# A change to a kernel

A Trainium2 kernel in Tile for eight cores. Each change is traced through the code before it is run; then its result is given, and at the end why.

## The inputs

From the reference program:

~~~python
D_MODEL = 1024
BATCH = 1
SEQ = 1024
DEPTH = 1
DEC_BATCH = 1
DEC_SEQ = 1024
PAST_LEN = 128
F_WIDTH = D_MODEL
F_GROUPS = 4
F_GROUP_DIM = F_WIDTH // F_GROUPS
H_WIDTH = D_MODEL
H_ORDER = 2
N_DIR = 2
SHORT_CONV = 3
FILT_EMB = 33
FILT_BANDS = (FILT_EMB - 1) // 2
FILT_HIDDEN = 64
N_BRANCH = 2
RMS_EPS = 1e-6
DECAY_TARGET = 1e-2
FAST_DECAY_PCT = 0.3
SLOW_DECAY_PCT = 1.5
PROJ_COLS = 2 * F_WIDTH + (H_ORDER + 1) * H_WIDTH + H_WIDTH + N_BRANCH * D_MODEL
kernel_name = "fourier_hyena_gated_encoder"
_drawn_inputs = setup_float32
def setup_float32(seed: int = 0) -> dict:
    key = jax.random.key(0)
    ks = jax.random.split(key, 20)
    f32 = jnp.float32
    nrm = lambda k, shape, s: jax.random.normal(k, shape, f32) * s
    base_decay = jnp.abs(jnp.linspace(math.log(DECAY_TARGET) / FAST_DECAY_PCT,
                                      math.log(DECAY_TARGET) / SLOW_DECAY_PCT,
                                      H_WIDTH, dtype=f32))
    decay = jnp.broadcast_to(base_decay, (DEPTH, N_DIR, H_ORDER, H_WIDTH))
    decay = decay + nrm(ks[11], (DEPTH, N_DIR, H_ORDER, H_WIDTH), 0.1)
    return {
        "x_prompt": nrm(ks[0], (BATCH, SEQ, D_MODEL), 1.0),
        "x_sample": nrm(ks[1], (DEC_BATCH, DEC_SEQ, D_MODEL), 1.0),
        "g_pre": 1.0 + nrm(ks[2], (DEPTH, D_MODEL), 0.02),
        "w_in": nrm(ks[3], (DEPTH, D_MODEL, PROJ_COLS), D_MODEL ** -0.5),
        "w_short": nrm(ks[4], (DEPTH, SHORT_CONV, 3 * H_WIDTH), SHORT_CONV ** -0.5),
        "filt_w1": nrm(ks[5], (DEPTH, FILT_EMB, FILT_HIDDEN), FILT_EMB ** -0.5),
        "filt_b1": nrm(ks[6], (DEPTH, FILT_HIDDEN), 0.1),
        "filt_freq1": 1.0 + nrm(ks[7], (DEPTH, FILT_HIDDEN), 0.05),
        "filt_w2": nrm(ks[8], (DEPTH, FILT_HIDDEN, FILT_HIDDEN), FILT_HIDDEN ** -0.5),
        "filt_b2": nrm(ks[9], (DEPTH, FILT_HIDDEN), 0.1),
        "filt_freq2": 1.0 + nrm(ks[10], (DEPTH, FILT_HIDDEN), 0.05),
        "filt_w3": nrm(ks[12], (DEPTH, FILT_HIDDEN, N_DIR * H_ORDER * H_WIDTH),
                       FILT_HIDDEN ** -0.5),
        "filt_decay": decay,
        "hyena_d": nrm(ks[13], (DEPTH, H_ORDER, H_WIDTH), 0.1),
        "w_fourier_out": nrm(ks[14], (DEPTH, F_WIDTH, D_MODEL), F_WIDTH ** -0.5),
        "w_hyena_out": nrm(ks[15], (DEPTH, H_WIDTH, D_MODEL), H_WIDTH ** -0.5),
        "b_merge": nrm(ks[16], (DEPTH, N_BRANCH * D_MODEL), 0.01),
        "w_out": nrm(ks[17], (DEPTH, D_MODEL, D_MODEL), D_MODEL ** -0.5),
        "g_post": 1.0 + nrm(ks[18], (DEPTH, D_MODEL), 0.02),
    }
def setup_float32(seed=0):
    import zlib
    import numpy as np
    out = dict(_drawn_inputs(seed))
    spreads = {}
    factors = {'w_short': 4.295,
     'filt_w1': 6.69,
     'filt_b1': 8.0,
     'filt_freq1': 8.0,
     'filt_w2': 6.327,
     'filt_b2': 8.0,
     'filt_freq2': 8.0,
     'filt_w3': 6.168,
     'filt_decay': 8.0,
     'hyena_d': 3.872,
     'w_hyena_out': 4.272,
     'b_merge': 8.0,
     'g_post': 12.266,
     'w_fourier_out': 3.627}
    for name, (base, spread) in spreads.items():
        noise = np.random.default_rng([zlib.crc32(name.encode()), seed]).standard_normal(out[name].shape)
        drawn = base * np.exp(spread * noise) if base else spread * noise
        out[name] = __import__('jax').numpy.asarray(drawn.astype(out[name].dtype))
    for name, factor in factors.items():
        out[name] = (out[name] * factor).astype(out[name].dtype)
    return out
def setup_inputs():
    return {k: jnp.asarray(v).astype(jnp.bfloat16) for k, v in setup_float32(0).items()}
~~~

## The kernel

This version passes the check below.

~~~python
import math
from contextlib import ExitStack
import ml_dtypes
import numpy as np
import concourse.bass as bass
from concourse import mybir
from concourse.kernels.custom_comms.mesh import tile_mesh_alltoall_device
from concourse.libnrt import CoreAddress, get_dma_mask_from_physical
from concourse.replica_groups import logical_to_physical_core_id
BF = mybir.dt.bfloat16
F32 = mybir.dt.float32
U16 = mybir.dt.uint16
ALU = mybir.AluOpType
ACTF = mybir.ActivationFunctionType
GROUPS = [list(range(8))]
NP_BF = ml_dtypes.bfloat16
L = 1024
MAGIC = float(1.5 * 2**23)
def input_shard_spec():
    rows = (None, ("core_a", "core_b", "hbm"), None)
    return {"x_prompt": rows, "x_sample": rows}
def _tiles(a):
    return a.reshape(-1, 128, a.shape[1]).transpose(1, 0, 2).reshape(128, -1)
def _constants():
    w0 = 2 * math.pi / L
    p = np.arange(128)
    n = np.arange(256)
    q = np.arange(256)
    Ce = np.cos(w0 * np.outer(n, 2 * q))
    Co = np.cos(w0 * np.outer(n, 2 * q + 1))
    Se = np.sin(w0 * np.outer(n, 2 * q))
    So = np.sin(w0 * np.outer(n, 2 * q + 1))
    So[0] = np.sin(math.pi * (2 * q + 1) / 2)
    k = np.concatenate([2 * q, 2 * q + 1])
    FC = np.cos(w0 * np.outer(n + 0.5, k))
    FS = np.sin(w0 * np.outer(n + 0.5, k))
    FS[:, 0] = (-1.0) ** n
    w = np.full(512, 1.0 / 512)
    w[0] = 1.0 / 1024
    IC = (FC * w).T
    IS = (FS * w).T
    c = {}
    c["kb"] = np.concatenate([_tiles(m) for m in (Ce, Co, Se, So)], axis=1)
    c["fcs"] = np.concatenate([_tiles(FC), _tiles(FS)], axis=1)
    c["ics"] = np.concatenate([_tiles(IC), _tiles(IS)], axis=1)
    t = np.arange(L)
    ft = []
    for par in range(2):
        ph = 2 * math.pi * (np.outer(n, 2 * q + par) % L) / L
        fc_, fs_ = np.cos(ph) / 32, np.sin(ph) / 32
        fs_[0] = (-1.0) ** q / 32
        ft += [_tiles(fc_), _tiles(fs_)]
    c["ft"] = np.concatenate(ft, axis=1)
    m = np.arange(256)
    four = []
    for half in range(2):
        kk = half * 64 + np.arange(64)
        pd = 2 * math.pi * (np.outer(m, kk) % 256) / 256
        cd = np.concatenate([np.cos(pd) / 16, np.sin(pd) / 16], axis=1)
        if half == 0:
            cd[:, 64] = np.cos(math.pi * m) / 16
        ch = np.concatenate([kk, [128 + 64 * half], 256 - kk[:0:-1]])
        pos = {x: i for i, x in enumerate(ch)}
        pm = np.zeros((128, 128))
        sc, sn = np.zeros((128, 128)), np.zeros((128, 128))
        for i, x in enumerate(ch):
            pm[pos[(256 - x) % 256], i] = 1.0
            if x == 128:
                sc[64, i] = 1.0
                continue
            f = min(x, 256 - x) - 64 * half
            sc[f, i] = 1.0
            if x > 0:
                sn[64 + f, i] = -1.0 if x < 128 else 1.0
        sg = np.where(np.arange(128) < (65 if half == 0 else 64), 1.0, -1.0)[:, None]
        four.append(np.concatenate([_tiles(cd), pm, sc, sn, sg], axis=1))
    c["four"] = np.stack(four)
    misc = np.zeros((128, 134))
    misc[:, 0] = (-1.0) ** p
    misc[:, 1:5] = ((-1.0) ** t[:512] / 32).reshape(4, 128).T
    misc[0, 5] = 1.0 / 32
    misc[:, 6:] = np.eye(128)
    c["misc"] = misc
    c["altrow"] = ((-1.0) ** q).reshape(1, 256)
    out = {key: np.ascontiguousarray(v.astype(NP_BF)) for key, v in c.items()}
    def feat(pos):
        bands = np.linspace(np.float32(1e-4), np.float32(15), 16, dtype=np.float32).astype(np.float64)
        ang = (2.0 * math.pi * pos / L)[:, None] * bands[None]
        z = np.concatenate([(pos / (L - 1))[:, None], np.cos(ang), -np.sin(ang)], axis=1)
        return z.T
    nn = np.concatenate([np.arange(-1, 257), np.arange(511, 769)]).astype(np.float64)
    out["z2"] = np.ascontiguousarray(np.concatenate([feat(nn), feat(1024 - nn)], axis=0).astype(np.float32))
    tt = np.zeros((128, 20), np.float32)
    for i in range(2):
        r = 128 * i + p
        for v, ps in enumerate((r, r - 1, 512 - r, 511 - r, 512 + r, 511 + r, 1024 - r, 1023 - r)):
            tt[:, v * 2 + i] = -ps / (L - 1.0)
    for v, ps in enumerate((256, 255, 768, 767)):
        tt[:, 16 + v] = -ps / (L - 1.0)
    out["tt"] = tt
    return out
def _gather_to_rank0(tc, cc, every, mine, sems):
    n = len(sems)
    w = mine.shape[1] // n
    for arm in tc.SwitchCoreId([mybir.EngineType.Pool], n=256):
        rank = arm.logical % 8
        phys = [logical_to_physical_core_id(arm.logical - rank + i, arm.node_id_4) for i in range(8)]
        masks = [get_dma_mask_from_physical(p, phys[0]) for p in phys]
        dst = CoreAddress.from_physical(phys[0])
        for j, sem in enumerate(sems):
            sl = slice(j * w, j * w + w)
            if rank == 0:
                cc.wait_inc(sem, sum(m.bit_count() for m in masks[1:]), acquire=[every[:, 1:8, sl]])
            else:
                cc.remote_dma(every[:, rank, sl], mine[:, sl], remote_sem=sem, pid=dst.pnc, routing_id=dst.rid, dma_engine_mask=masks[rank])
def kernel(tc, ins, outs):
    nc = tc.nc
    C = {k: nc.inline_tensor(v, name="const_" + k) for k, v in _constants().items()}
    w_in = ins["w_in"][0]
    w_in3 = w_in.rearrange("(k p) c -> p k c", p=128)
    xs = (ins["x_prompt"][0], ins["x_sample"][0])
    V = nc.vector
    TT = nc.vector.tensor_tensor
    with ExitStack() as es:
        P = lambda name, bufs=1: es.enter_context(tc.sbuf_pool(name=name, bufs=bufs))
        one = P("one")
        b16 = P("b16", 2)
        b8 = P("b8", 1)
        b4 = P("b4", 7)
        c4 = P("c4", 6)
        c2 = P("c2", 6)
        f2 = P("f2", 3)
        s2 = P("s2", 8)
        work = P("work", 2)
        ps = es.enter_context(tc.psum_pool(name="ps", bufs=3))
        pf = es.enter_context(tc.psum_pool(name="pf", bufs=3))
        pt = es.enter_context(tc.psum_pool(name="pt", bufs=2))
        def psum():
            return ps.tile([128, 512], F32, name="acc")
        def psumf():
            return pf.tile([128, 512], F32, name="accf")
        def psumt():
            return pt.tile([128, 1024], BF, name="tacc")
        def big(name):
            return b8.tile([128, 4096], BF, name=name, tag="b8")
        def wt(name):
            return b4.tile([128, 8, 256], BF, name=name, tag="b4")
        dma = nc.sync.dma_start
        dma2 = nc.scalar.dma_start
        dma3 = nc.gpsimd.dma_start
        EN = mybir.EngineType
        HEAD = tc.manual_schedule(engines={EN.PE, EN.DVE, EN.Activation, EN.SP})
        HEAD.__enter__()
        ones = one.tile([128, 128], BF, name="ones")
        V.memset(ones[:], 1.0)
        warm = one.tile([1, 2], F32, name="warm")
        V.memset(warm[:], 0.0)
        xown = [f2.tile([128, 1024], BF, name=f"xown{s}", tag="f2") for s in range(2)]
        misc = one.tile([128, 134], BF, name="misc")
        grow = f2.tile([1, 1024], BF, name="grow", tag="mir", bufs=1)
        arow = f2.tile([1, 512], BF, name="arow", tag="fy", bufs=1)
        z2 = c4.tile([66, 516], F32, name="z2", tag="c4")
        w1b = one.tile([66, 128], BF, name="w1b")
        w2b = one.tile([128, 128], BF, name="w2b")
        frow = f2.tile([1, 513], BF, name="frow", tag="fd", bufs=1)[:, 0:512].rearrange("p (i a b) -> p i a b", i=4, a=2)
        w3 = [one.tile([128, 4, 128], BF, name=f"w3{h}") for h in range(2)]
        tt = one.tile([128, 20], F32, name="tt")
        ad = one.tile([128, 4, 128], BF, name="ad")
        ident = misc[:, 6:134]
        onesf = one.tile([128, 128], F32, name="onesf")
        nhalf = one.tile([128, 1], F32, name="nhalf")
        hid = one.tile([128, 643], BF, name="hid")
        V.memset(w1b[:], 0.0)
        V.memset(w2b[:], 0.0)
        V.memset(nhalf[:], -0.5)
        V.memset(onesf[:], 1.0)
        for h in range(2):
            V.memset(w3[h][64 - 64 * h : 128 - 64 * h], 0.0)
        V.memset(hid[:, 516:643], 0.0)
        dma(out=xown[0][:], in_=xs[0])
        dma2(out=misc[:], in_=C["misc"][:, :])
        dma(out=xown[1][:], in_=xs[1])
        nc.scalar.activation(warm[:], warm[:], ACTF.Silu)
        dma2(out=grow[:], in_=ins["g_pre"][0:1, :])
        dma2(out=z2[:], in_=C["z2"][:, :])
        for h in range(2):
            dma2(out=w2b[64 * h : 64 * h + 64, 64 * h : 64 * h + 64], in_=ins["filt_w2"][0])
        for i, nm in enumerate(("filt_freq1", "filt_b1", "filt_b2", "filt_freq2")):
            if i < 2:
                dma3(out=frow[:, i], in_=ins[nm][0:1].unsqueeze(1).to_broadcast([1, 2, 64]))
                dma3(out=w1b[33 * i : 33 * i + 33, 64 * i : 64 * i + 64], in_=ins["filt_w1"][0])
        pid = nc.partition_id()
        half = pid % 2
        wsec = one.tile([128, 5, 8, 128], BF, name="wsec")
        COLS = (2048, 3072, 4096, 5120)
        def load_sec(e):
            dma(out=wsec[:, e], in_=w_in3[:, :, bass.ds(COLS[e] + pid * 128, 128)])
        load_sec(0)
        for i, nm in ((2, "filt_b2"), (3, "filt_freq2")):
            dma(out=frow[:, i], in_=ins[nm][0:1].unsqueeze(1).to_broadcast([1, 2, 64]))
        dcy = ins["filt_decay"][0].rearrange("a b c -> (a b) c")[:, bass.ds(pid * 128, 128)]
        dma(out=arow[:].rearrange("p (f c) -> p f c", f=4), in_=dcy.unsqueeze(0))
        for h in range(2):
            dma(
                out=w3[h][64 * h : 64 * h + 64],
                in_=ins["filt_w3"][0].rearrange("k (f c) -> k f c", c=1024)[:, :, bass.ds(pid * 128, 128)],
            )
        dma(out=tt[:], in_=C["tt"][:, :])
        wsh = one.tile([128, 3, 3], BF, name="wsh")
        def spin(n, acc):
            for i in range(n):
                nc.tensor.matmul(acc[:, 0:128], ones[:], ones[:], start=(i == 0), stop=(i == n - 1))
        spin(20, psumf())
        own = [one.tile([128, 8, 128], BF, name=f"own{s}") for s in range(2)]
        xnT = [b16.tile([128, 8, 8, 128], BF, name=f"xnT{s}", tag="b16") for s in range(2)]
        xg = [c4.tile([128, 8, 128], F32, name=f"xg{s}", tag="c4") for s in range(2)]
        f4 = one.tile([128, 4], F32, name="f4")
        w1f = one.tile([66, 128], F32, name="w1f")
        w2f = one.tile([128, 128], F32, name="w2f")
        ss = [work.tile([128, 1], F32, name="ss") for s in range(2)]
        tps = [psumt() for s in range(2)]
        for s in range(2):
            junk = s2.tile([128, 1024], BF, name="junk", tag="s2")
            nc.scalar.activation(junk[:], xown[s][:], ACTF.Square, scale=1.0 / 32, accum_out=ss[s][:])
            for kk in range(8):
                nc.tensor.transpose(tps[s][:, kk * 128 : kk * 128 + 128], xown[s][:, kk * 128 : kk * 128 + 128], ident)
            if s == 0:
                gacc = psumf()
                for kk in range(8):
                    nc.tensor.matmul(gacc[:, kk : kk + 1], grow[:, kk * 128 : kk * 128 + 128], ones[0:1, 0:1], start=True, stop=True)
                gT = one.tile([128, 8], F32, name="gT")
                V.tensor_scalar(ss[0][:], ss[0][:], 1e-6, None, ALU.add)
                V.tensor_copy(gT[:], gacc[:, 0:8])
        tp3 = [t[:].rearrange("p (k t) -> p k t", k=8) for t in tps]
        nc.scalar.copy(w1f[:], w1b[:])
        for kk in range(8):
            nc.scalar.activation(xg[1][:, kk], tp3[1][:, kk], ACTF.Copy, scale=gT[:, kk : kk + 1])
        def lift(s, h):
            cs = slice(4 * h, 4 * h + 4)
            TT(xg[s][:, cs], tp3[s][:, cs], gT[:, cs].unsqueeze(2).to_broadcast([128, 4, 128]), ALU.mult)
        rstd = [work.tile([128, 1], F32, name="rstd") for s in range(2)]
        diag = [work.tile([128, 128], F32, name="diag") for s in range(2)]
        def power(s):
            if s == 1:
                V.tensor_scalar(ss[s][:], ss[s][:], 1e-6, None, ALU.add)
            nc.gpsimd.tensor_tensor(rstd[s][:], ss[s][:], nhalf[:], ALU.pow)
        def factor(s):
            V.tensor_scalar(diag[s][:], ident, rstd[s][:], None, ALU.mult)
            bc = psumf()
            nc.tensor.matmul(bc[:, 0:128], onesf[:], diag[s][:], start=True, stop=True)
            return bc
        def scale(s, bc, cs):
            return TT(own[s][:, cs], xg[s][:, cs], bc[:, 0:128].unsqueeze(1).to_broadcast([128, cs.stop - cs.start, 128]), ALU.mult)
        h1 = c4.tile([128, 516], F32, name="h1", tag="c4")
        SC = 6.2831850
        def layer(w, x):
            ps_ = [psum() for b in range(2)]
            for b in range(2):
                nc.tensor.matmul(ps_[b][:, :258], w[:], x[:, 258 * b : 258 * b + 258], start=True, stop=True)
            return ps_
        def wave(ps_, f, f0, out):
            us = [c2.tile([128, 258], F32, name="u", tag="c2") for b in range(2)]
            rnd = [c2.tile([128, 258], F32, name="rnd", tag="c2") for b in range(2)]
            for b in range(2):
                V.tensor_scalar(us[b][:], ps_[b][:, :258], f4[:, f : f + 1], f4[:, f0 : f0 + 1], ALU.add, ALU.mult)
            for b in range(2):
                V.tensor_scalar(rnd[b][:], us[b][:], MAGIC, MAGIC, ALU.add, ALU.subtract)
            for b in range(2):
                TT(us[b][:], us[b][:], rnd[b][:], ALU.subtract)
                nc.scalar.activation(out[:, 258 * b : 258 * b + 258], us[b][:], ACTF.Sin, scale=SC)
        power(0)
        lift(0, 0)
        bc0 = factor(0)
        lift(0, 1)
        power(1)
        facc = psumf()
        for i in range(4):
            nc.tensor.matmul(facc[:, i : i + 1], frow[:, i].rearrange("p a b -> p (a b)"), ones[0:1, 0:1], start=True, stop=True)
        scale(0, bc0, slice(0, 4))
        V.tensor_copy(f4[:], facc[:, 0:4])
        V.tensor_scalar(f4[:, 0:4:3], f4[:, 0:4:3], 1.0 / (2 * math.pi), None, ALU.mult)
        l1 = layer(w1f, z2)
        aacc = psum()
        nc.tensor.matmul(aacc[:], ones[0:1, :], arow[:], start=True, stop=True)
        nc.scalar.activation(ad[:].rearrange("p f c -> p (f c)"), aacc[:], ACTF.Abs)
        nc.scalar.copy(w2f[:], w2b[:])
        bc1 = factor(1)
        wave(l1, 1, 0, h1)
        scale(0, bc0, slice(4, 8))
        scale(1, bc1, slice(0, 4))
        V.tensor_copy(wsec[0:1, 1, 0, 0:1], own[1][0:1, 3, 0:1])
        spin(18, pt.tile([128, 512], F32, name="tacc"))
        wave(layer(w2f, h1), 2, 3, hid)
        scale(1, bc1, slice(4, 8))
        for rows, c0 in ((slice(0, 64), 0), (slice(64, 128), 259), (slice(0, 64), 258), (slice(64, 128), 1)):
            V.memset(hid[rows, c0 : c0 + 1], 0.0)
        ttx = one.tile([128, 20], F32, name="ttx")
        V.scalar_tensor_tensor(ttx[:], hid[:, 496:516], 0.0, tt[:], ALU.mult, ALU.add)
        kb = c4.tile([128, 4, 2, 256], BF, name="kb", tag="c4")
        fcs = one.tile([128, 2, 2, 512], BF, name="fcs")
        ics = one.tile([128, 2, 4, 256], BF, name="ics")
        dcol = one.tile([128, 2], BF, name="dcol")
        bm = one.tile([128, 16], BF, name="bm")
        altrow = one.tile([128, 256], BF, name="altrow")
        nc.gpsimd.memset(altrow[:], 0.0)
        for ap in (wsec[0:1, 2, 0, 0:1], wsec[0:1, 3, 0, 0:1], kb[0:1, 0, 0, 0:1], fcs[0:1, 0, 0, 0:1], ics[0:1, 0, 0, 0:1], bm[0:1, 0:1], dcol[0:1, 0:1], altrow[0:1, 0:1], wsh[0:1, 0, 0:1]):
            V.tensor_copy(ap, own[1][0:1, 7, 0:1])
        HEAD.__exit__(None, None, None)
        load_sec(1)
        PARTS = ((0, 0, 4), (0, 4, 8), (1, 0, 8))
        with tc.collective(replica_groups=GROUPS, shared_outs=[xnT[0][:], xnT[1][:]], sems=3) as cc:
            for (s, k0, k1), sem in zip(PARTS, cc.sems):
                cc.remote_dma_broadcast_einops(
                    xnT[s][:].rearrange("p r k t -> p r (k t)")[:, :, k0 * 128 : k1 * 128],
                    own[s][:, k0:k1].rearrange("p k t -> p (k t)"),
                    remote_sem=sem,
                    repeat="R p f -> S p R f",
                )
            for (s, k0, k1), sem in zip(PARTS, cc.sems):
                cc.wait_inc(sem, 16, acquire=[xnT[s][:, :, k0:k1]])
        with nc.allow_non_contiguous_dma(reason="small"):
            dma(out=wsh[:], in_=ins["w_short"][0].rearrange("k (s c) -> c k s", c=1024)[bass.ds(pid * 128, 128)])
            dma(out=dcol[:], in_=ins["hyena_d"][0].rearrange("o c -> c o")[bass.ds(pid * 128, 128)])
        dma(out=kb[:].rearrange("p a b c -> p (a b c)"), in_=C["kb"][:, :])
        dma(out=altrow[0:1], in_=C["altrow"][:, :])
        load_sec(2)
        load_sec(3)
        dma(out=fcs[:].rearrange("p a b c -> p (a b c)"), in_=C["fcs"][:, :])
        dma(out=ics[:].rearrange("p a b c -> p (a b c)"), in_=C["ics"][:, :])
        with nc.allow_non_contiguous_dma(reason="small"):
            dma(out=bm[:], in_=ins["b_merge"][0].rearrange("(k p) -> p k", p=128))
        def inproj(sec, s, hf):
            acc = pre.pop((sec, s, hf), None)
            k0 = 4 if acc else 0
            acc = acc or psumf()
            for kk in range(k0, 8):
                mm_ = nc.tensor.matmul(acc[:], wsec[:, sec, kk], xnT[s][:, 4 * hf : 4 * hf + 4, kk], start=(kk == 0), stop=(kk == 7))
                first_mm.setdefault((sec, s, hf), mm_)
            return acc
        pps, first_mm, pre = {}, {}, {}
        def prefill(sec, hf):
            acc = pre[sec, 0, hf] = psumf()
            for kk in range(4):
                nc.tensor.matmul(acc[:], wsec[:, sec, kk], xnT[0][:, 4 * hf : 4 * hf + 4, kk], start=(kk == 0), stop=False)
        def hv_steps(sec, s, after=None):
            pp = f2.tile([128, 1026], BF, name="pp", tag="pp", bufs=3)
            nc.gpsimd.memset(pp[:, 0:1], 0.0)
            nc.gpsimd.memset(pp[:, 1025:1026], 0.0)
            pps[sec, s] = pp
            for hf in range(2):
                acc = inproj(sec, s, hf)
                with tc.issue_after(after[hf]) if after and after[hf] is not None else ExitStack():
                    (V.tensor_copy if sec < 2 and s == 0 else nc.scalar.copy)(pp[:, 1 + hf * 512 : 513 + hf * 512], acc[:])
                yield
        def hv_in(sec, s):
            for _ in hv_steps(sec, s):
                pass
        def hv(sec, s):
            if (sec, s) not in pps:
                hv_in(sec, s)
            pp = pps[sec, s]
            t1 = s2.tile([128, 1024], BF, name=f"hv{sec}{s}", tag="s2")
            nc.scalar.activation(t1[:], pp[:, 1:1025], ACTF.Copy, scale=wshf[:, 1, sec : sec + 1])
            for tap, o in ((0, 0), (2, 2)):
                a0 = f2.tile([128, 1024], BF, name="a0", tag="f2")
                V.tensor_scalar(a0[:], pp[:, o : o + 1024], wshf[:, tap, sec : sec + 1], None, ALU.mult)
                TT(t1[:], t1[:], a0[:], ALU.add)
            return t1
        def gate_in(s):
            hgs = f2.tile([128, 1024], BF, name="hgs", tag="hgs", bufs=2)
            for hf in range(2):
                acc = inproj(3, s, hf)
                nc.scalar.activation(hgs[:, hf * 512 : hf * 512 + 512], acc[:], ACTF.Silu)
            return hgs
        hold = ExitStack()
        w3f = [t[:].rearrange("p f c -> p (f c)") for t in w3]
        adf = ad[:].rearrange("p f c -> p (f c)")
        asc, desc = 0, 1
        VAR = ((asc, 0, 1), (asc, 1, 0), (desc, 0, 259), (desc, 1, 260), (asc, 0, 259), (asc, 1, 258), (desc, 0, 1), (desc, 1, 2))
        Hb = big("H")
        H = Hb[:].rearrange("p (v i c) -> p v i c", v=8, i=2)
        def steps():
            for sec in range(2):
                yield from hv_steps(sec, 0, ((None, hts[1].ins), (hts[2].ins, hts[4].ins if len(hts) > 4 else None))[sec])
        hts = []
        v0 = steps()
        PEONLY = tc.manual_schedule(engines={mybir.EngineType.PE})
        PEONLY.__enter__()
        prefill(0, 0)
        prefill(0, 1)
        for v in range(8):
            rows, d_, c0 = VAR[v]
            ev = work.tile([128, 2, 256], BF, name="ev", bufs=3)
            pp = psum()
            for i in range(2):
                evx = nc.scalar.activation(ev[:, i], adf[:, d_ * 256 : d_ * 256 + 256], ACTF.Exp, scale=ttx[:, v * 2 + i : v * 2 + i + 1])
                nc.tensor.matmul(
                    pp[:, i * 256 : i * 256 + 256], hid[:, c0 + 128 * i : c0 + 128 * i + 128], w3f[rows][:, d_ * 256 : d_ * 256 + 256], start=True, stop=True
                )
            taps = TT(H[:, v], pp[:].rearrange("p (a b) -> p a b", a=2), ev[:], ALU.mult)
            hts.append(taps)
            for _ in range({2: 3, 4: 1}.get(v, 0)):
                next(v0, None)
        PEONLY.__exit__(None, None, None)
        e5 = c2.tile([1, 4, 256], BF, name="e5", tag="c2")
        h5 = c2.tile([1, 4, 256], BF, name="h5", tag="c2")
        hold.enter_context(tc.issue_after(evx.ins))
        for b in range(2):
            p5 = psum()
            for d_ in range(2):
                v = 2 * b + d_
                nc.scalar.activation(e5[:, v], adf[0:1, d_ * 256 : d_ * 256 + 256], ACTF.Exp, scale=ttx[0:1, 16 + v : 17 + v])
                o = (257, 256, 515, 514)[v]
                nc.tensor.matmul(p5[:, d_ * 256 : d_ * 256 + 256], hid[:, o : o + 128], w3f[asc][:, d_ * 256 : d_ * 256 + 256], start=True, stop=True)
            TT(h5[:, 2 * b : 2 * b + 2], p5[0:1].rearrange("p (a b) -> p a b", a=2), e5[:, 2 * b : 2 * b + 2], ALU.mult)
        hold.close()
        hv_in(0, 1)
        h5a = c2.tile([128, 4, 256], BF, name="h5a", tag="c2")
        nc.gpsimd.memset(h5a[:], 0.0)
        V.tensor_single_scalar(h5a[0:1].bitcast(U16), h5[:].bitcast(U16), 0x7FFF, ALU.bitwise_and)
        habs = [c4.tile([128, 2048], BF, name=f"habs{i}", tag="c4") for i in range(2)]
        for i in range(2):
            ab_ = nc.scalar.activation(habs[i][:], Hb[:, i * 2048 : i * 2048 + 2048], ACTF.Abs)
        hold.enter_context(tc.issue_after(ab_.ins))
        h0 = gate_in(0)
        hold.close()
        nxt = hv_steps(1, 1)
        next(nxt)
        pn = psum()
        for o in range(2):
            for i in range(16):
                nc.tensor.matmul(pn[:, o : o + 1], habs[i // 8][:, (i % 8) * 256 + o * 128 : (i % 8) * 256 + o * 128 + 128], ones[:, 0:1], start=(i == 0), stop=False)
            for v in range(4):
                pn_last = nc.tensor.matmul(pn[:, o : o + 1], h5a[:, v, o * 128 : o * 128 + 128], ones[:, 0:1], start=False, stop=(v == 3))
        with tc.issue_after(pn_last.ins):
            next(nxt)
        wfv = wt("wfv")
        wfT = wt("wfT")[:].rearrange("p (a b) c -> p a (b c)", a=2)
        dma(out=wfv[:], in_=w_in3[:, :, bass.ds((pid // 2) * 256, 256)])
        four = one.tile([128, 641], BF, name="four")
        dma(out=four[:], in_=C["four"][bass.ds(half, 1)].rearrange("o p f -> (o p) f"))
        cd = four[:, 0:256].rearrange("p (k c) -> p k c", k=2)
        perm, sel = four[:, 256:384], four[:, 384:640]
        dma(out=wsec[:, 4, :, 0:64], in_=w_in3[:, :, bass.ds(1024 + (pid // 2) * 256 + half * 64, 64)])
        dma(out=wsec[:, 4, :, 65:128], in_=w_in3[:, :, bass.ds(1024 + (pid // 2) * 256 + 129 + 64 * ((pid + 1) % 2), 63)])
        with nc.allow_non_contiguous_dma(reason="one column"):
            dma(out=wsec[:, 4, :, 64:65], in_=w_in3[:, :, bass.ds(1024 + (pid // 2) * 256 + 128 + half * 64, 1)])
        ft = wt("ft")[:].rearrange("p (a m i) l -> p a m i l", a=2, m=2)
        dma(out=ft.rearrange("p a m i l -> p (a m i l)"), in_=C["ft"][:, :])
        hold.enter_context(tc.issue_after(first_mm[1, 1, 1].ins))
        for cti in range(2):
            tp = psumt()
            for kk in range(8):
                nc.tensor.transpose(tp[:, kk * 128 : kk * 128 + 128], wfv[:, kk, cti * 128 : cti * 128 + 128], ident)
            nc.scalar.copy(wfT[:, cti], tp[:])
        wab = one.tile([128, 8, 128], BF, name="wab")
        for kk in range(0, 8, 4):
            acc = psumf()
            for b in range(4):
                for cti in range(2):
                    nc.tensor.matmul(acc[:, b * 128 : b * 128 + 128], wfT[:, cti, (kk + b) * 128 : (kk + b) * 128 + 128], cd[:, cti], start=(cti == 0), stop=(cti == 1))
            nc.scalar.copy(wab[:, kk : kk + 4], acc[:].rearrange("p (a b) -> p a b", a=4))
        hold.close()
        rn = one.tile([128, 2], F32, name="rn")
        dn = one.tile([128, 2], BF, name="dn")
        dnr = one.tile([1, 256], BF, name="dnr")
        wshf = one.tile([128, 3, 3], F32, name="wshf")
        with tc.issue_after(taps.ins):
            V.tensor_copy(wshf[:], wsh[:])
        PAIRS = (
            ((H[:, 0:3:2], H[:, 1:4:2]), (0, 1)),
            ((H[:, 3:0:-2], H[:, 5:8:2]), (1, 3)),
            ((H[:, 4:7:2], H[:, 2::-2]), (2, 0)),
        )
        Q = []
        for kn in range(3):
            (a, b), (xa, xb) = PAIRS[kn]
            F = c4.tile([128, 2, 2, 512], BF, name="F", tag="c4")
            f_ = lambda x: x.rearrange("p v i c -> p v (i c)")
            TT(F[:, 0], f_(a), f_(b), ALU.add)
            TT(F[:, 1], f_(a), f_(b), ALU.subtract)
            q_ = c4.tile([128, 4, 512], BF, name="Qk", tag="c4")
            TT(q_[:, 0:2], F[:, :, 0], F[:, :, 1], ALU.add)
            TT(q_[:, 2:4], F[:, :, 0], F[:, :, 1], ALU.subtract)
            TT(q_[0:1, 3, 0:256], h5[:, xa], h5[:, xb], ALU.add)
            TT(q_[0:1, 1, 0:256], h5[:, xa], h5[:, xb], ALU.subtract)
            if kn:
                TT(q_[:], q_[:], Q[0][:], ALU.subtract)
            Q.append(q_)
        K0 = one.tile([128, 2, 2, 4, 128], BF, name="K0")
        KD = one.tile([128, 2, 2, 4, 2, 128], BF, name="KD")
        K0B = one.tile([1, 2, 128], BF, name="K0B")
        KDB = one.tile([1, 2, 2, 128], BF, name="KDB")
        def spectrum(kn, m):
            for par in range(2):
                mat = 2 * m + par
                qi = (0, 2, 3, 1)[mat]
                pk = psum()
                for b in range(2):
                    for i in range(2):
                        nc.tensor.matmul(
                            pk[:, b * 256 : b * 256 + 256], kb[:, mat, i, b * 128 : b * 128 + 128], Q[kn][:, qi, i * 256 : i * 256 + 256], start=(i == 0), stop=(i == 1 and mat > 0)
                        )
                    if mat == 0:
                        nc.tensor.matmul(pk[:, b * 256 : b * 256 + 256], altrow[:, b * 128 : b * 128 + 128], Q[kn][:, 3, 0:256], start=False, stop=True)
                src = pk[:].rearrange("p (q o c) -> p o q c", q=2, o=2)
                for o in range(2):
                    dst = K0[:, o, m, 2 * par : 2 * par + 2] if kn == 0 else KD[:, o, m, 2 * par : 2 * par + 2, kn - 1]
                    nc.scalar.copy(dst, src[:, o])
            if m == 0:
                pk = psum()
                for i in range(2):
                    nc.tensor.matmul(pk[:, 0:256], misc[:, 0:128], Q[kn][:, 0, i * 256 : i * 256 + 256], start=(i == 0), stop=False)
                nc.tensor.matmul(pk[:, 0:256], ident, Q[kn][:, 3, 0:256], start=False, stop=True)
                nc.scalar.copy(K0B[:] if kn == 0 else KDB[:, :, kn - 1], pk[0:1, :256].rearrange("p (o c) -> p o c", o=2))
        for kn in range(3):
            spectrum(kn, 1)
        V.reciprocal(rn[:], pn[:, 0:2])
        TT(dn[:], dcol[:], pn[:, 0:2], ALU.mult)
        pd = psum()
        for o in range(2):
            nc.tensor.matmul(pd[:, o * 128 : o * 128 + 128], dn[:, o : o + 1].to_broadcast([128, 128]), ident, start=True, stop=True)
        nc.scalar.copy(dnr[:], pd[0:1, 0:256])
        for kn in range(3):
            rw = Q[kn][0:1, 0:3:2, 0:256]
            TT(rw, rw, dnr[:].unsqueeze(1).to_broadcast([1, 2, 256]), ALU.subtract if kn else ALU.add)
            spectrum(kn, 0)
        blk = lambda t: t[:].rearrange("p (b t) -> p b t", b=2)
        marks, gate_src = [], []
        def forward(o, s, hi, lo, copy=nc.scalar.copy):
            eo = c2.tile([128, 2, 2, 256], BF, name="eo", tag="c2")
            TT(eo[:, 0], hi, lo, ALU.add)
            marks.append(TT(eo[:, 1], hi, lo, ALU.subtract))
            if o == 1:
                gate_src.append(eo[0:1, 0, 0, 0:1])
            tp = psumt()
            for m in range(2):
                for jt in range(2):
                    for b in range(2):
                        c0 = ((m * 2 + jt) * 2 + b) * 128
                        nc.tensor.transpose(tp[:, c0 : c0 + 128], eo[:, m, b, jt * 128 : jt * 128 + 128], ident)
            eoT = c2.tile([128, 1024], BF, name="eoT", tag="c2")
            copy(eoT[:], tp[:])
            U = c4.tile([128, 2, 4, 2, 128], BF, name="U", tag="c4")
            for m in range(2):
                for hq in range(2):
                    acc = psum()
                    for b in range(2):
                        qt = hq * 2 + b
                        for jt in range(2):
                            c0 = (m * 2 + jt) * 256
                            nc.tensor.matmul(acc[:, b * 256 : b * 256 + 256], fcs[:, m, jt, qt * 128 : qt * 128 + 128], eoT[:, c0 : c0 + 256], start=(jt == 0), stop=(jt == 1))
                    nc.scalar.copy(U[:, m, hq * 2 : hq * 2 + 2, ::-1], acc[:].rearrange("p (q b c) -> p q b c", q=2, b=2))
            return U
        def multiply(o, U):
            Us = c2.tile([128, 2, 4, 128], BF, name="Us", tag="c2")
            TT(Us[:], U[:, :, :, 0], U[:, :, :, 1], ALU.add)
            A = c4.tile([128, 2, 4, 2, 128], BF, name="A", tag="c4")
            B = c4.tile([128, 2, 4, 2, 128], BF, name="B", tag="c4")
            TT(A[:], KD[:, o], U[:], ALU.mult)
            TT(B[:], KD[:, o], U[:, ::-1], ALU.mult)
            TT(B[0:1, 0, 0], KDB[:, o], U[0:1, 1, 0], ALU.mult)
            a_ = c2.tile([128, 2, 4, 128], BF, name="a_", tag="c2")
            b_ = c2.tile([128, 2, 4, 128], BF, name="b_", tag="c2")
            TT(a_[:], K0[:, o], Us[:], ALU.mult)
            TT(b_[:], K0[:, o], Us[:, ::-1], ALU.mult)
            TT(b_[0:1, 0, 0], K0B[:, o], Us[0:1, 1, 0], ALU.mult)
            TT(a_[:, 0], a_[:, 0], a_[:, 1], ALU.subtract)
            TT(a_[:, 1], b_[:, 0], b_[:, 1], ALU.add)
            Y = A
            TT(Y[:, 0], A[:, 0], A[:, 1], ALU.subtract)
            TT(Y[:, 1], B[:, 0], B[:, 1], ALU.add)
            for m in range(2):
                TT(Y[:, m], Y[:, m], a_[:, m].unsqueeze(2).to_broadcast([128, 4, 2, 128]), ALU.add)
            return Y
        def inverse(o, Y):
            EO = c2.tile([128, 2, 2, 256], BF, name="EO", tag="c2")
            for b in range(2):
                acc = psum()
                for m in range(2):
                    for i in range(4):
                        nc.tensor.matmul(acc[:, m * 256 : m * 256 + 256], Y[:, m, i, b], ics[:, m, i], start=(i == 0), stop=(i == 3))
                nc.scalar.activation(EO[:, b], acc[:].rearrange("p (m j) -> p m j", m=2), ACTF.Copy, scale=rn[:, o : o + 1])
            yy = c2.tile([128, 2, 2, 256], BF, name="yy", tag="c2")
            TT(yy[:, 0], EO[:, :, 0], EO[:, :, 1], ALU.add)
            TT(yy[:, 1], EO[:, :, 0], EO[:, :, 1], ALU.subtract)
            return yy
        def first(s):
            v_ = blk(vt[s])
            return forward(0, s, v_[:, :, 256:512], v_[:, :, 255::-1], V.tensor_copy)
        def middle(s, Y):
            yy = inverse(0, Y)
            g_ = blk(x1[s])
            zz = work.tile([128, 2, 2, 256], BF, name="zz", bufs=1)
            TT(zz[:, 0], yy[:, 0], g_[:, :, 256:512], ALU.mult)
            TT(zz[:, 1], yy[:, 1], g_[:, :, 255::-1], ALU.mult)
            return forward(1, s, zz[:, 0], zz[:, 1])
        vt = [hv(0, s) for s in range(2)]
        U0, U1 = first(0), first(1)
        x1 = [hv(1, s) for s in range(2)]
        sg = one.tile([128, 1], F32, name="sg")
        nsg = one.tile([128, 1], F32, name="nsg")
        with tc.issue_after(marks[1].ins):
            V.tensor_copy(sg[:], four[:, 640:641])
            V.tensor_scalar(nsg[:], four[:, 640:641], -1.0, None, ALU.mult)
        x2 = []
        zhT = [one.tile([128, 8, 128], BF, name=f"zhT{s}") for s in range(2)]
        def gated(s, hgs):
            x_ = hv(2, s)
            TT(x_[:], x_[:], hgs[:], ALU.mult)
            x2.append(x_)
        def last(s, Y):
            yy = inverse(1, Y)
            zh = x2[s]
            g_ = blk(zh)
            TT(g_[:, :, 256:512], yy[:, 0], g_[:, :, 256:512], ALU.mult)
            TT(g_[:, :, 0:256], yy[:, 1, :, ::-1], g_[:, :, 0:256], ALU.mult)
            tile_mesh_alltoall_device(tc, zhT[s][:], zh[:].rearrange("p (r t) -> p r t", r=8), replica_groups=GROUPS)
        zfT = [one.tile([128, 8, 128], BF, name=f"zfT{s}") for s in range(2)]
        def fourier(s):
            ab = [psumf(), psumf()]
            for hf in range(2):
                for kk in range(8):
                    nc.tensor.matmul(ab[hf][:], wab[:, kk], xnT[s][:, 4 * hf : 4 * hf + 4, kk], start=(kk == 0), stop=(kk == 7))
            fd = f2.tile([128, 513], BF, name="fd", tag="fd", bufs=1)
            mir = f2.tile([128, 512], F32, name="mir", tag="mir", bufs=1)
            nc.scalar.copy(mir[:], ab[1][:])
            V.scalar_tensor_tensor(fd[:, 1:512], mir[:, 511:0:-1], sg[:], ab[0][:, 1:512], ALU.mult, ALU.add)
            V.tensor_copy(fd[:, 0:1], ab[0][:, 0:1])
            V.tensor_copy(fd[:, 512:513], mir[:, 0:1])
            ff = f2.tile([128, 2, 256], BF, name="ff", tag="fy", bufs=1)
            for a, sc_ in enumerate((sg, nsg)):
                V.scalar_tensor_tensor(ff[:, a], fd[:, 512:256:-1], sc_[:], fd[:, 0:256], ALU.mult, ALU.add)
            yield
            LCS = f2.tile([128, 4, 256], BF, name="LCS", tag="LCS", bufs=1)
            for i in range(0, 4, 2):
                acc = psumf()
                for b in range(2):
                    nc.tensor.matmul(acc[:, b * 256 : b * 256 + 256], ff[:, i // 2, b * 128 : b * 128 + 128], sel, start=True, stop=True)
                nc.scalar.copy(LCS[:, i : i + 2], acc[:].rearrange("p (a b) -> p a b", a=2))
            acc = pt.tile([128, 512], F32, name="tacc")
            nc.tensor.matmul(acc[:, 0:256], fd[:, 256:384], sel, start=True, stop=True)
            nc.scalar.copy(LCS[0:1, 0:4:2, 128:256], acc[0:1, 0:256].rearrange("p (a b) -> p a b", a=2))
            yield
            acc = psumf()
            for a in range(2):
                for i in range(2):
                    for m in range(2):
                        nc.tensor.matmul(acc[:, a * 256 : a * 256 + 256], LCS[:, 2 * a + i, m * 128 : m * 128 + 128], ft[:, a, m, i], start=(i + m == 0), stop=(i + m == 2))
            fy = f2.tile([128, 512], BF, name="fy", tag="fy", bufs=1)
            nc.scalar.copy(fy[:].rearrange("p (l a) -> p a l", a=2), acc[:].rearrange("p (a l) -> p a l", a=2))
            acm = psumf()
            for i in range(2):
                nc.tensor.matmul(acm[:, 0:1], LCS[:, i, 0:128], misc[:, 1 + i : 2 + i], start=(i == 0), stop=False)
            nc.tensor.matmul(acm[:, 0:1], LCS[:, 0, 128:256], misc[:, 5:6], start=False, stop=True)
            fym = work.tile([128, 1], F32, name="fym")
            nc.scalar.copy(fym[:], acm[:, 0:1])
            yield
            fgs = s2.tile([128, 1024], BF, name=f"zf{s}", tag="s2")
            for hf in range(2):
                ac2 = psumf()
                for kk in range(8):
                    nc.tensor.matmul(ac2[:], wsec[:, 4, kk], xnT[s][:, 4 * hf : 4 * hf + 4, kk], start=(kk == 0), stop=(kk == 7))
                nc.scalar.activation(fgs[:, hf * 512 : hf * 512 + 512], ac2[:], ACTF.Silu)
            acp = psumf()
            nc.tensor.matmul(acp[:, 0:511], perm, fy[:, 1:512], start=True, stop=True)
            zf = fgs
            TT(zf[:, 0:512], fy[:], fgs[:, 0:512], ALU.mult)
            V.tensor_scalar(zf[:, 512:513], fgs[:, 512:513], fym[:], None, ALU.mult)
            TT(zf[:, 513:1024], acp[:, 510::-1], fgs[:, 513:1024], ALU.mult)
            tile_mesh_alltoall_device(tc, zfT[s][:], zf[:].rearrange("p (r t) -> p r t", r=8), replica_groups=GROUPS)
            yield
        bmh = one.tile([128, 16], F32, name="bmh")
        gtb = []
        def merge_gates():
            gtb.append(big("gt")[:].rearrange("p (g s c) -> p g s c", g=16, s=2))
            gt = gtb[0]
            with tc.issue_after(marks[1].ins):
                V.tensor_scalar(bmh[:], bm[:], 0.5, None, ALU.mult)
            for j in range(8):
                wm = wt(f"wm{j}")
                dma(out=wm[:], in_=w_in3[:, :, 6144 + j * 256 : 6400 + j * 256])
                acc = psumf()
                for b in range(2):
                    for s in range(2):
                        for kk in range(8):
                            c0 = b * 256 + s * 128
                            nc.tensor.matmul(acc[:, c0 : c0 + 128], wm[:, kk, b * 128 : b * 128 + 128], own[s][:, kk], start=(kk == 0), stop=(kk == 7))
                for b in range(2):
                    g = 2 * j + b
                    nc.scalar.activation(gt[:, g].rearrange("p s c -> p (s c)"), acc[:, b * 256 : b * 256 + 256], ACTF.Tanh, scale=0.5, bias=bmh[:, g : g + 1])
                yield
        mg = merge_gates()
        fo = [fourier(s) for s in range(2)]
        step = lambda *gs: [next(g, None) for g in gs]
        Y0 = multiply(0, U0)
        hv_in(2, 0)
        U0 = middle(0, Y0)
        step(fo[0])
        Y1 = multiply(0, U1)
        step(mg)
        step(fo[0])
        hv_in(2, 1)
        h1 = gate_in(1)
        U1 = middle(1, Y1)
        gated(0, h0)
        step(fo[0])
        Y0 = multiply(1, U0)
        step(fo[0], mg)
        step(fo[1], mg)
        last(0, Y0)
        gated(1, h1)
        step(fo[1], mg)
        Y1 = multiply(1, U1)
        step(fo[1], mg)
        step(fo[1], mg)
        last(1, Y1)
        step(mg, mg, mg)
        gt = gtb[0]
        wfo = [wt(f"wfo{j}") for j in range(4)]
        who = [wt(f"who{j}") for j in range(4)]
        wo = [c4.tile([128, 2, 1024], BF, name=f"wo{j}", tag="c4") for j in range(4)]
        wfs = ins["w_fourier_out"][0].rearrange("(g x) c -> x g c", x=256)
        for j in range(4):
            cs = slice(256 * j, 256 * j + 256)
            for hf in range(2):
                dst = wfo[j][:, hf::2]
                dma(out=dst[0:64], in_=wfs[64 * hf : 64 * hf + 64, :, cs])
                dma(out=dst[65:128], in_=wfs[193 - 64 * hf : 256 - 64 * hf, :, cs])
                dma(out=dst[64:65], in_=wfs[128 + 64 * hf : 129 + 64 * hf, :, cs])
        for j in range(4):
            dma(out=who[j][:], in_=ins["w_hyena_out"][0].rearrange("(k p) c -> p k c", p=128)[:, :, 256 * j : 256 * j + 256])
        for j in range(4):
            dma(out=wo[j][:], in_=ins["w_out"][0].rearrange("(k p) c -> p k c", p=128)[:, 2 * j : 2 * j + 2])
        gpost = one.tile([128, 1024], BF, name="gpost", tag="gbc")
        V.tensor_copy(gpost[0:1, 0:1], gate_src[0])
        dma(out=gpost[:], in_=ins["g_post"][0:1, :].to_broadcast([128, 1024]))
        every = [xnT[s][:].rearrange("p r k t -> p r (k t)") for s in range(2)]
        with tc.collective(replica_groups=GROUPS, shared_outs=every, sems=9) as cc:
            passed = cc.remote_sem_update_broadcast(cc.sems[8]).ins
            cc.wait_inc(cc.sems[8], passed.remote_sem_inc(), acquire=every)
            mfs = [s2.tile([128, 8, 128], BF, name=f"mf{s}", tag="s2") for s in range(2)]
            for j in range(4):
                acc = psumf()
                for s in range(2):
                    for b in range(2):
                        c0 = s * 256 + b * 128
                        for R in range(8):
                            nc.tensor.matmul(acc[:, c0 : c0 + 128], wfo[j][:, R, b * 128 : b * 128 + 128], zfT[s][:, R], start=(R == 0), stop=(R == 7))
                for s in range(2):
                    V.scalar_tensor_tensor(
                        mfs[s][:, 2 * j : 2 * j + 2], gt[:, 2 * j : 2 * j + 2, s], 1.0, acc[:, s * 256 : s * 256 + 256].rearrange("p (a b) -> p a b", a=2), ALU.add, ALU.mult
                    )
            sl_ = lambda hf: slice(hf * 512, hf * 512 + 512)
            def hyena(s, g):
                mm = c2.tile([128, 4, 128], BF, name=f"mm{s}{g}", tag="c2")
                acc = psumf()
                for b in range(4):
                    for R in range(8):
                        o = (b % 2) * 128
                        nc.tensor.matmul(acc[:, b * 128 : b * 128 + 128], who[2 * g + b // 2][:, R, o : o + 128], zhT[s][:, R], start=(R == 0), stop=(R == 7))
                V.scalar_tensor_tensor(mm[:], gt[:, 8 + 4 * g : 12 + 4 * g, s], 1.0, acc[:].rearrange("p (a b) -> p a b", a=4), ALU.add, ALU.mult)
                return mm, TT(mm[:], mm[:], mfs[s][:, 4 * g : 4 * g + 4], ALU.add)
            def project(s, mm):
                xr = f2.tile([128, 1024], BF, name="xr", tag="f2")
                dma(out=xr[:], in_=xs[s])
                og = [f2.tile([128, 512], F32, name="og", tag=t, bufs=1) for t in ("mir", "LCS")]
                ssq = work.tile([128, 2], F32, name="ssq")
                accs = [psumf(), psumf()]
                for hf, cts in ((0, range(4)), (1, range(1)), (0, range(4, 8)), (1, range(1, 8))):
                    for ct in cts:
                        nc.tensor.matmul(accs[hf][:], mm[ct // 4][:, ct % 4], wo[ct // 2][:, ct % 2, sl_(hf)], start=(ct == 0), stop=(ct == 7))
                for hf in range(2):
                    junk = f2.tile([128, 512], BF, name="junk2", tag="f2")
                    nc.scalar.activation(junk[:], accs[hf][:], ACTF.Square, scale=1.0 / 64, accum_out=ssq[:, hf : hf + 1])
                    V.scalar_tensor_tensor(og[hf][:], accs[hf][:], 0.5, gpost[:, sl_(hf)], ALU.mult, ALU.mult)
                    if hf == 0:
                        V.tensor_scalar(ssq[:, 0:1], ssq[:, 0:1], 1e-6, None, ALU.add)
                rs = work.tile([128, 1], F32, name="rs")
                TT(ssq[:, 0:1], ssq[:, 0:1], ssq[:, 1:2], ALU.add)
                nc.gpsimd.tensor_tensor(rs[:], ssq[:, 0:1], nhalf[:], ALU.pow)
                return og, rs, xr
            def finish(s, og, rs, xr):
                res = f2.tile([128, 1024], BF, name="res", tag="f2")
                for q in range(4):
                    sl = slice(q * 256, q * 256 + 256)
                    V.scalar_tensor_tensor(res[:, sl], og[q // 2][:, q % 2 * 256 : q % 2 * 256 + 256], rs[:], xr[:, sl], ALU.mult, ALU.add)
                _gather_to_rank0(tc, cc, every[s], res[:], cc.sems[4 * s : 4 * s + 4])
                dma(out=outs[s][0, 0:128], in_=res[:])
                ov = outs[s][0].rearrange("(r p) f -> p r f", p=128)
                for q in range(4):
                    sl = slice(q * 256, q * 256 + 256)
                    (dma2 if s == 1 and q % 2 else dma)(out=ov[:, 1:8, sl], in_=every[s][:, 1:8, sl])
            TAIL = tc.manual_schedule(engines={EN.PE, EN.DVE})
            TAIL.__enter__()
            p0 = project(0, [hyena(0, g)[0] for g in range(2)])
            m10, _ = hyena(1, 0)
            finish(0, *p0)
            m11, _ = hyena(1, 1)
            p1 = project(1, [m10, m11])
            finish(1, *p1)
            TAIL.__exit__(None, None, None)
~~~

## The check

Each version is built for the chip and then run in the instruction-level simulator with its race detector on. The run must end, and the outputs must be finite and agree with the reference within bounds. A version can fail by a data race, a semaphore race, a deadlock, NaN or inf, wrong values, a read of memory that it has not written, or a refusal by the build. The simulator fills memory that was never written with NaN and refuses most reads of bytes that still belong to an earlier tile. Tile gives a tile its slot at its first write; tiles of one tag take their slots in the order in which the code first writes them, while other ready work may be reordered; a deadlock over slots is found when the kernel is built.

## Change 1, to the kernel above

~~~diff
--- before.py
+++ after.py
@@ -718,7 +718,7 @@
         step(mg, mg, mg)
         gt = gtb[0]
         wfo = [wt(f"wfo{j}") for j in range(4)]
-        who = [wt(f"who{j}") for j in range(4)]
+        who = [wt(f"who{j}") if j < 3 else c4.tile([128, 8, 256], BF, name="who3", tag="c4") for j in range(4)]
         wo = [c4.tile([128, 2, 1024], BF, name=f"wo{j}", tag="c4") for j in range(4)]
         wfs = ins["w_fourier_out"][0].rearrange("(g x) c -> x g c", x=256)
         for j in range(4):
@@ -740,17 +740,13 @@
             passed = cc.remote_sem_update_broadcast(cc.sems[8]).ins
             cc.wait_inc(cc.sems[8], passed.remote_sem_inc(), acquire=every)
             mfs = [s2.tile([128, 8, 128], BF, name=f"mf{s}", tag="s2") for s in range(2)]
-            for j in range(4):
+            def waves(s, g):
                 acc = psumf()
-                for s in range(2):
-                    for b in range(2):
-                        c0 = s * 256 + b * 128
-                        for R in range(8):
-                            nc.tensor.matmul(acc[:, c0 : c0 + 128], wfo[j][:, R, b * 128 : b * 128 + 128], zfT[s][:, R], start=(R == 0), stop=(R == 7))
-                for s in range(2):
-                    V.scalar_tensor_tensor(
-                        mfs[s][:, 2 * j : 2 * j + 2], gt[:, 2 * j : 2 * j + 2, s], 1.0, acc[:, s * 256 : s * 256 + 256].rearrange("p (a b) -> p a b", a=2), ALU.add, ALU.mult
-                    )
+                for b in range(4):
+                    o = (b % 2) * 128
+                    for R in range(8):
+                        nc.tensor.matmul(acc[:, b * 128 : b * 128 + 128], wfo[2 * g + b // 2][:, R, o : o + 128], zfT[s][:, R], start=(R == 0), stop=(R == 7))
+                V.scalar_tensor_tensor(mfs[s][:, 4 * g : 4 * g + 4], gt[:, 4 * g : 4 * g + 4, s], 1.0, acc[:].rearrange("p (a b) -> p a b", a=4), ALU.add, ALU.mult)
             sl_ = lambda hf: slice(hf * 512, hf * 512 + 512)
             def hyena(s, g):
                 mm = c2.tile([128, 4, 128], BF, name=f"mm{s}{g}", tag="c2")
@@ -760,7 +756,8 @@
                         o = (b % 2) * 128
                         nc.tensor.matmul(acc[:, b * 128 : b * 128 + 128], who[2 * g + b // 2][:, R, o : o + 128], zhT[s][:, R], start=(R == 0), stop=(R == 7))
                 V.scalar_tensor_tensor(mm[:], gt[:, 8 + 4 * g : 12 + 4 * g, s], 1.0, acc[:].rearrange("p (a b) -> p a b", a=4), ALU.add, ALU.mult)
-                return mm, TT(mm[:], mm[:], mfs[s][:, 4 * g : 4 * g + 4], ALU.add)
+                TT(mm[:], mm[:], mfs[s][:, 4 * g : 4 * g + 4], ALU.add)
+                return mm
             def project(s, mm):
                 xr = f2.tile([128, 1024], BF, name="xr", tag="f2")
                 dma(out=xr[:], in_=xs[s])
@@ -793,10 +790,12 @@
                     (dma2 if s == 1 and q % 2 else dma)(out=ov[:, 1:8, sl], in_=every[s][:, 1:8, sl])
             TAIL = tc.manual_schedule(engines={EN.PE, EN.DVE})
             TAIL.__enter__()
-            p0 = project(0, [hyena(0, g)[0] for g in range(2)])
-            m10, _ = hyena(1, 0)
+            for g in range(2):
+                waves(0, g)
+            p0 = project(0, [hyena(0, g) for g in range(2)])
+            waves(1, 0)
             finish(0, *p0)
-            m11, _ = hyena(1, 1)
-            p1 = project(1, [m10, m11])
+            waves(1, 1)
+            p1 = project(1, [hyena(1, g) for g in range(2)])
             finish(1, *p1)
             TAIL.__exit__(None, None, None)
~~~

### Trace

1. The hunks in order.
 - `who`: entry 3 leaves tag `b4` (7 slots) for `c4` (6 slots), shape `[128, 8, 256]` BF.
 - The loop over `j` that filled `mfs[0]` and `mfs[1]` becomes `waves(s, g)`, with one `psumf()` bank per call.
 - `hyena` returns `mm` alone, and the add becomes a plain statement.
 - The tail order is now waves(0,0), waves(0,1), hyena(0,0), hyena(0,1), project 0, waves(1,0), finish 0, waves(1,1), hyena(1,0), hyena(1,1), project 1, finish 1. All of it is inside `TAIL`, which fixes PE and DVE order.

2. Does `who3` fit a `c4` slot? It takes 8·256·2 = 4096 bytes per partition. `xg` in that tag is 8·128·4 = 4096, and `U` is 2·4·2·128·2 = 4096. The slot size does not grow and no pool gains a buffer, so SBUF use is unchanged. Its DMA, `dma(out=who[j][:], in_=...[:, :, 256 * j : 256 * j + 256])`, has the same [128, 8, 256] shape as the other three.

3. Can the `c4` slots deadlock? The tail's first writes in this tag are `who3`, then `wo0` to `wo3`: five tiles for six slots, so none of the five waits for another to be released. The tiles before them are the last `U`, `A` and `B` of the two streams. Their final reader is `inverse(1, Y)` in `last(1, Y1)`, in code ahead of every tail load, and it needs neither `who` nor `wo`. At worst a `wo` load waits for `Y` to be consumed, and that wait ends.

4. What about `b4`? Formerly `wfo0-3` and `who0-3` were eight tiles in seven slots, so `who3` waited for the release of a `wfo`. Under the new order `wfo[0]` and `wfo[1]` are read last by waves(1,0), after project 0. Project 0 needs hyena(0,1), which reads `who[3]`. In `b4` that would be a cycle: `who3` waits for `wfo`, and `wfo`'s last reader waits for `who3`. The change leaves 4 + 3 = 7 tiles in seven slots. Earlier owners are `wfv`, `wfT`, `ft` and `wm0-7`, whose readers are the folding code, `fourier` and `merge_gates`. `fo[1]` gets its four steps and `mg` nine calls for eight yields, so all those readers are emitted before the tail. The cycle does not form.

5. Are the values of `waves` the same? Old: block 2j+b of `mfs[s]` came from `wfo[j]`, columns b·128. New: block 4g+b comes from `wfo[2 * g + b // 2]`, columns (b%2)·128. For g=0, b=0: block 0, `wfo[0]`, columns 0. For g=0, b=3: block 3, `wfo[1]`, columns 128. For g=1, b=2: block 6, `wfo[3]`, columns 0. For g=1, b=3: block 7, `wfo[3]`, columns 128. Each equals 2·(2g+b//2)+b%2. The gate slice `gt[:, 4g:4g+4, s]` is [128, 4, 128], the accumulator view with a=4 is [128, 4, 128], and the output slice agrees.

6. Do four accumulation groups in one bank disturb each other? Each block runs R=0 with `start=True` to R=7 before the next block starts. The Trainium skill's PSUM page says the first matmul's flag clears written-bits over the bank, not data. Finished blocks therefore keep their sums, and no group is open when another starts. The bank is exactly 4·128 fp32 = 2 KiB. The DVE instruction has one PSUM tensor input (`acc`); `gt` is in SBUF, so the operands are legal.

7. Is every `mfs` half written before it is read? `hyena(0, g)` reads `mfs[0][:, 4g:4g+4]` after waves(0,0) and waves(0,1). Both `hyena(1, g)` calls follow waves(1,0) and waves(1,1). Writers and readers are DVE instructions through tracked tiles, so Tile supplies the waits. In tag `s2`, `mf0` is first written before `mf1`, as in the code's order. Of the eight slots only the two `hv2` and two `zf` tiles can still be held by late exchanges, so slots exist.

8. Can the three `accf` banks lock under a fixed PE and DVE order? Call them a, b, c.
 - waves00 a, waves01 b, hyena00 c.
 - hyena01 takes a after waves00's DVE read.
 - project 0 takes b and c after the reads of waves01 and hyena00.
 - waves10 takes a after hyena01's read.
 - waves11 takes b after project 0's Square and DVE read.
 - hyena10 takes c likewise, and hyena11 a after waves10's read.
 - project 1 takes b and c after waves11 and hyena10.

 Each awaited DVE read precedes, in DVE order, anything depending on the later matmul. The DVE read of waves10 sits before finish 0, and that of waves11 after it; finish 0 waits for `rs` from Pool, which needs only project 0.

9. The `f2`, `mir` and `LCS` slots: the order xr, two junk2, res, then the second xr, is unchanged, since finish 0 still precedes project 1. `og` of stream 1 reuses single buffers read by finish 0, whose DVE reads come earlier. `c2` holds four `mm` tiles in six slots.

10. Could moving work across finish 0 make cores wait in a ring? Finish 0 sends to rank 0, where the gather semaphores are waited on. Before, finish 0 sat behind both `zfT` tiles and `zhT[1]` in PE and DVE order; now it sits behind `zfT[0]`, `zfT[1]` (waves10) and `zhT[0]`. `zhT[1]` is first needed afterwards, but its exchange is issued in `last(1, Y1)`, ahead of this collective in code. The insides of `tile_mesh_alltoall_device` are not printed. On the printed lines nothing in that exchange depends on a tail instruction.

11. The semaphores of the collective, its nine-semaphore split and the `every` acquires are untouched. Tail matmuls read `zfT`, `zhT`, `wfo`, `who`, `wo` and the `mm` tiles, none of which is in `xnT`, so rank 0's remote writes meet no new reader. Both callers of `hyena` fit the new return: `project` receives lists of tiles and indexes `mm[ct // 4][:, ct % 4]`.

12. Weighing: no fault was found. The riskiest new access is hyena(0,1)'s read of `who[3]` while `wfo` is still held for stream 1, and `c4.tile([128, 8, 256], BF, name="who3", tag="c4")` closes it. What remains is a possible scheduling interaction of the earlier fixed order with exchanges that are not printed. The forecast is a pass.

Verdict before the run: it passes the check (chance of passing: 88 in 100).

### Result

The version passed the check.

## Why change 1 passed

A near version deadlocked:

~~~text
concourse.bass_interp.DeadlockException: Deadlock detected!
Tile who3_1775 (needed by I-1807, InstDMACopy from kernel.py::732) is waiting for a slot of tag 'b4' of pool 'b4' (bufs=7); all of that tag's slots are held by wfo0_1768, wfo1_1769, wfo2_1770, wfo3_1771, who0_1772, who1_1773, who2_1774.
If the tiles on a line above must be live at the same time, raise bufs= for their tag or give some of them another tag.
Core 0, ins I-1945, InstMatmult from kernel.py::757 deadlocked waiting for instruction I-1807, InstDMACopy from kernel.py::732 to complete in instruction I-1945
[cut]
~~~

From that version to this one:

~~~diff
--- before.py
+++ after.py
@@ -719,5 +719,5 @@
         gt = gtb[0]
         wfo = [wt(f"wfo{j}") for j in range(4)]
-        who = [wt(f"who{j}") for j in range(4)]
+        who = [wt(f"who{j}") if j < 3 else c4.tile([128, 8, 256], BF, name="who3", tag="c4") for j in range(4)]
         wo = [c4.tile([128, 2, 1024], BF, name=f"wo{j}", tag="c4") for j in range(4)]
         wfs = ins["w_fourier_out"][0].rearrange("(g x) c -> x g c", x=256)
~~~

The change was most exposed in the slots of tag `b4`. The new tail runs `project(0, ...)` before `waves(1, 0)`. So `hyena(0, 1)` reads `who[3]` (`who[2 * g + b // 2]` with g=1, b=2 or 3) while all four `wfo` tiles still have stream 1's matmuls ahead of them, and PE's order is fixed by `TAIL`.

With `who = [wt(f"who{j}") for j in range(4)]`, eight tiles share seven slots. The near version's message shows the result: `who3_1775` waits for a slot of `b4`, held by `wfo0` to `wfo3` and `who0` to `who2`, and I-1945, a matmul, waits for that load, I-1807. The tiles' releases depend on PE work queued behind the blocked matmul.

The one line that differs, `c4.tile([128, 8, 256], BF, name="who3", tag="c4")`, leaves seven tiles for seven slots. In `c4` it makes five tiles with `wo0` to `wo3`, for six slots, and it needs 4096 bytes, as `U` does.

The kernel before the change kept `who3` in `b4` safely: its `for j in range(4)` loop finished both streams' reads of each `wfo[j]` before any `hyena`. The rule comes from the message and the code: a slot is freed only after its tile's last access, which for these tiles is a matmul's read.

On a chip. No chip run of this version is shown, and a pass in the simulator leaves that open.

The trace in hindsight. The forecast was right, and step 4 decided it: it describes the cycle that the near version hit, and counts 4 + 3 = 7. Recounted: `mg` is called nine times for eight yields (six single calls and three at the end), as step 4 says, so every `wm` reader precedes the tail. Step 10 rested on the unprinted body of `tile_mesh_alltoall_device`; the run completed, which settles that doubt for the simulator only.

To carry over. When work under a fixed engine order is regrouped so that a tile's last reader moves behind a consumer of a later tile of the same tag, count that tag's tiles against its slots again.
